# A change to a kernel

A Trainium2 kernel in raw Bass. Each change is traced through the code before it is run; then its result is given, and at the end why.

## The inputs

From the reference program:

~~~python
D_MODEL = 1024
BATCH = 1
SEQ = 256
DEPTH = 2
DEC_BATCH = 8
DEC_SEQ = 1
PAST_LEN = 2048
PAGE_SIZE = 128
POOL_WIDTH = D_MODEL // 2
LRU_WIDTH = D_MODEL - POOL_WIDTH
MIX_WIDTH = POOL_WIDTH + LRU_WIDTH
IN_WIDTH = POOL_WIDTH + 2 * LRU_WIDTH
POOL_WINDOWS = (2, 4, 8, 16)
N_POOL_GROUPS = len(POOL_WINDOWS)
POOL_GROUP_DIM = POOL_WIDTH // N_POOL_GROUPS
POOL_BUF = max(POOL_WINDOWS) - 1
N_LRU_HEADS = 8
LRU_HEAD_DIM = LRU_WIDTH // N_LRU_HEADS
CONV_WIDTH = 4
LRU_C = 8.0
D_FF = 128 * int(round(8 * D_MODEL / 3 / 128))
N_MOD = 9
ALPHA = (2 * DEPTH) ** 0.25
BETA = (8 * DEPTH) ** -0.25
LN_EPS = 1e-5
kernel_name = "hybrid_pool_rglru_macaron_deepnorm_step"
_drawn_inputs = setup_inputs
def setup_inputs(seed: int = 0) -> dict:
    key = jax.random.key(seed)
    ks = jax.random.split(key, 32)
    f32 = jnp.float32
    n = lambda k, s, sc: jax.random.normal(k, s, f32) * sc
    u = jax.random.uniform(ks[20], (DEPTH, LRU_WIDTH), f32, 0.9, 0.999)
    s = u ** (1.0 / LRU_C)
    lam = jnp.log(s) - jnp.log1p(-s)
    return {
        "x_prompt": n(ks[0], (BATCH, SEQ, D_MODEL), 1.0),
        "x_sample": n(ks[1], (DEC_BATCH, DEC_SEQ, D_MODEL), 1.0),
        "state_pool": n(ks[2], (DEPTH, DEC_BATCH, POOL_BUF, POOL_WIDTH), 1.0),
        "state_conv": n(ks[3], (DEPTH, DEC_BATCH, CONV_WIDTH - 1, LRU_WIDTH), 1.0),
        "state_rglru": n(ks[4], (DEPTH, DEC_BATCH, LRU_WIDTH), 0.5),
        "c_prompt": n(ks[5], (BATCH, D_MODEL), 1.0),
        "c_sample": n(ks[6], (DEC_BATCH, D_MODEL), 1.0),
        "w_ada": n(ks[7], (DEPTH, D_MODEL, N_MOD * D_MODEL), 0.1 * D_MODEL ** -0.5),
        "b_ada": n(ks[8], (DEPTH, N_MOD * D_MODEL), 0.01),
        "ffn1_wgu": n(ks[9], (DEPTH, D_MODEL, 2 * D_FF), D_MODEL ** -0.5),
        "ffn1_wdown": n(ks[10], (DEPTH, D_FF, D_MODEL), BETA * D_FF ** -0.5),
        "w_in": n(ks[11], (DEPTH, D_MODEL, IN_WIDTH), D_MODEL ** -0.5),
        "w_out": n(ks[12], (DEPTH, MIX_WIDTH, D_MODEL), BETA * MIX_WIDTH ** -0.5),
        "w_pool": n(ks[13], (DEPTH, N_POOL_GROUPS, POOL_GROUP_DIM, POOL_GROUP_DIM), POOL_GROUP_DIM ** -0.5),
        "pool_scale": 1.0 + n(ks[14], (DEPTH, POOL_WIDTH), 0.1),
        "conv_w": n(ks[15], (DEPTH, CONV_WIDTH, LRU_WIDTH), CONV_WIDTH ** -0.5),
        "conv_b": n(ks[16], (DEPTH, LRU_WIDTH), 0.01),
        "w_rg_a": n(ks[17], (DEPTH, N_LRU_HEADS, LRU_HEAD_DIM, LRU_HEAD_DIM), LRU_HEAD_DIM ** -0.5),
        "b_rg_a": n(ks[18], (DEPTH, LRU_WIDTH), 0.01),
        "w_rg_x": n(ks[19], (DEPTH, N_LRU_HEADS, LRU_HEAD_DIM, LRU_HEAD_DIM), LRU_HEAD_DIM ** -0.5),
        "b_rg_x": n(ks[21], (DEPTH, LRU_WIDTH), 0.01),
        "lru_lambda": lam,
        "ffn2_wgu": n(ks[22], (DEPTH, D_MODEL, 2 * D_FF), D_MODEL ** -0.5),
        "ffn2_wdown": n(ks[23], (DEPTH, D_FF, D_MODEL), BETA * D_FF ** -0.5),
        "ln_g": 1.0 + n(ks[24], (DEPTH, 3, D_MODEL), 0.02),
        "ln_b": n(ks[25], (DEPTH, 3, D_MODEL), 0.02),
    }
def setup_inputs(seed=0):
    import zlib
    import numpy as np
    out = dict(_drawn_inputs(seed))
    spreads = {}
    factors = {'b_rg_a': 26.194, 'b_rg_x': 8.0}
    for name, (base, spread) in spreads.items():
        noise = np.random.default_rng([zlib.crc32(name.encode()), seed]).standard_normal(out[name].shape)
        drawn = base * np.exp(spread * noise) if base else spread * noise
        out[name] = __import__('jax').numpy.asarray(drawn.astype(out[name].dtype))
    for name, factor in factors.items():
        out[name] = (out[name] * factor).astype(out[name].dtype)
    return out
~~~

## The kernel

This version passes the check below. Parts that the changes do not touch are left out, as marked.

~~~python
from contextlib import ExitStack
import concourse.bass as bass
from concourse import mybir
from concourse.alu_op_type import AluOpType as ALU
ACT = mybir.ActivationFunctionType
F32 = mybir.dt.float32
F32R = mybir.dt.float32r
AX_X = mybir.AxisListType.X
P = 128
SLOTS = 3
ADA_SLOTS = 4
WINDOWS = (2, 4, 8, 16)
SIGMOID_AND_TANH, LOG_AND_EXP = 2, 6
class Own:
    def __init__(self, eng, sem):
        self.eng, self.sem, self.n = eng, sem, 0
    def did(self, ins):
        ins.then_inc(self.sem, 1)
        self.n += 1
    def wait(self):
        self.eng.wait_ge(self.sem, self.n)
    def then(self, ins):
        self.did(ins)
        self.wait()
def trunk(nc: bass.Bass, x_prompt, x_sample, state_pool, state_conv, state_rglru, c_prompt, c_sample,
# ... lines 26 to 28 left out
    DEPTH, D, _ = w_in.shape
    TP = x_prompt.shape[1]
    B = x_sample.shape[0]
    T = TP + B
    DT = D // P
    FT = ffn1_wdown.shape[1] // P
    WT = pool_scale.shape[1] // P
    BUF = state_pool.shape[2]
    CW = conv_w.shape[1]
    NMOD = w_ada.shape[2] // D
    HD = w_rg_a.shape[2]
    C = 1 + B
    ALPHA = (2 * DEPTH) ** 0.25
    EPS = 1e-5 / ALPHA ** 2
    LRU_C = 8.0
    assert (DEPTH, TP, B, DT, FT, WT, CW, HD, BUF) == (2, 256, 8, 8, 21, 4, 4, 64, 15)
    UP_UNITS, DOWN_UNITS, IN_UNITS, OUT_UNITS = FT, 12, 6, 6
    UNITS = 2 * (UP_UNITS + DOWN_UNITS) + IN_UNITS + OUT_UNITS
    UP = (0, UP_UNITS + DOWN_UNITS + IN_UNITS + OUT_UNITS)
    DOWN = (UP[0] + UP_UNITS, UP[1] + UP_UNITS)
    IN = DOWN[0] + DOWN_UNITS
    OUT = IN + IN_UNITS
    ALL_UNITS = DEPTH * UNITS
    OUT_PLAN = [(0, 2, 0), (2, 3, 0), (5, 3, 0), (0, 2, 1), (2, 3, 1), (5, 3, 1)]
    def width(g):
        u = g % UNITS
        if OUT <= u < UP[1]:
            return 4 * OUT_PLAN[u - OUT][1] * P
        if DOWN[0] <= u < IN or u >= DOWN[1]:
            return 14 * P
        return 16 * P
    S1, SC1, G1, S2, SC2, G2, S3, SC3, G3 = range(NMOD)
    CHUNKS = 4
    HALVES = 2
    VECTORS = DEPTH * NMOD
    AFTER = {2: 9, 3: 15, 4: 20, 5: 26, 9: 57, 10: 65, 12: 85, 13: 93, 14: 101}
    FIRST_HALF = {AFTER[a]: a for a in AFTER}
    LOAD_BEHIND = {2: (4, 4), 3: (15, 16), 4: (21, 22), 5: (26, 27), 6: (32, 33), 7: (38, 38), 8: (46, 46),
                   9: (50, 51), 10: (63, 64), 11: (71, 72), 12: (82, 83), 13: (91, 92), 14: (99, 100), 15: (107, 108),
                   16: (116, 116), 17: (124, 124)}
    BEHIND = {}
# ... lines 70 to 72 left out
    QUARTER = 2 * P
    SLICE = 4 * P
    SLICES = D // SLICE
    SLICE_TILES = SLICE // P
    PIECES = 2 * HALVES
    N_BIAS = 3
    N_ROWS = 9
    N_HEADS = 5
    STATS = 3 * DEPTH
    HALF = 4 * P
    BLOCKS = ((0, 0), (1, 0), (0, 1), (1, 1))
    MODS = 3 * DT + 2
    HIGHS = 3 * (DT + 1) + 2
    with ExitStack() as ctx:
        def sb(name, shape, dt=F32, c=ctx):
            return c.enter_context(nc.sbuf_tensor(name, shape, dt))
        def sem(name):
            return ctx.enter_context(nc.semaphore(name))
# ... lines 91 to 98 left out
        sqs = sb("sqs", [P, DT, T])
# ... lines 100 to 122 left out
            ys_rows = sb("ys_rows", [B, D], c=c4)
# ... lines 124 to 132 left out
        h_full = sb("h_full", [P, T])
        zsum = sb("zsum", [P, T])
# ... lines 135 to 138 left out
        token_mean = sb("token_mean", [P, 2])
        token_rstd = sb("token_rstd", [P, 2 + B])
# ... lines 141 to 143 left out
        mean_w = sb("mean_w", [P, P])
        shift_w = sb("shift_w", [P, P])
        eps = sb("eps", [P, 1])
# ... lines 147 to 159 left out
        bank = [ctx.enter_context(nc.psum_tensor(f"bank{i}", [P, 512], F32)) for i in range(8)]
        MEAN, VAR = 4, 5
        ROWS = 2
        GATES = ((0, 0, 4), (0, 1, 5), (1, 0, 0), (1, 1, 1), (0, 2, 2), (0, 3, 3), (1, 2, 0), (1, 3, 1))
        def bias_mod(l):
            return pT[:, l, 0:NMOD * DT].rearrange("p (v m) -> p v m", v=NMOD)
        def ln_g_of(l, i):
            return pT[:, l, (NMOD + i) * DT:(NMOD + i + 1) * DT]
        def ln_b_of(l, i):
            return pT[:, l, (NMOD + 3 + i) * DT:(NMOD + 4 + i) * DT]
        def q_of(l, i):
            return qT[:, l, WT * i:WT * (i + 1)]
        def taps_of(l):
            return qT[:, l, WT:5 * WT].rearrange("p (k m) -> p k m", k=CW)
        PSC, CB, BA, BX, LAM = 0, 5, 6, 7, 8
# ... lines 175 to 180 left out
        stored = sem("stored")
        rows_stored = sem("rows_stored")
        y_stored = sem("y_stored")
        norm_landed = sem("norm_landed")
        samples_less_mean = sem("samples_less_mean")
        token_var = sem("token_var")
        y_ready = sem("y_ready")
        sample_steps = sem("sample_steps")
        consts = sem("consts")
        lo_split = sem("lo_split")
        half_split = sem("half_split")
        units_done = sem("units_done")
        tile_done = sem("tile_done")
        gate_read = sem("gate_read")
        up_read = sem("up_read")
        evicted = sem("evicted")
# ... lines 197 to 217 left out
        sums_ready = sem("sums_ready")
        mean_out = sem("mean_out")
        var_out = sem("var_out")
        centred = sem("centred")
        squared = sem("squared")
        mean_squared = sem("mean_squared")
        var_ready = sem("var_ready")
        std_ready = sem("std_ready")
        rstd_ready = sem("rstd_ready")
# ... lines 227 to 253 left out
        fin_copied = sem("fin_copied")
# ... lines 255 to 263 left out
        def ready(eng, g):
            eng.wait_ge(lo_split, g + 1)
        block = ctx.enter_context(nc.Block())
        @block.sync
        def _(sync):
            def load_unit(g):
                l, u, slot = g // UNITS, g % UNITS, g % SLOTS
                if g >= SLOTS:
                    ready(sync, g - SLOTS)
                if u < DOWN[0] or UP[1] <= u < DOWN[1]:
                    f = int(u >= UP[1])
                    half = raw[:, slot].rearrange("p (h k c) -> p h k c", h=2, c=P)
                    for h in range(2):
                        sync.dma_start(half[:, h], gu_view[f][l, h, u - UP[f]]).then_inc(w_landed[slot], 16)
                elif u < IN or u >= DOWN[1]:
                    f = int(u >= DOWN[1])
                    pair, third = divmod(u - DOWN[f], 3)
                    dst = raw[:, slot].rearrange("p (k c) -> p k c", c=2 * P)
                    for a, b in ((0, 4), (4, 7)):
                        sync.dma_start(dst[:, a:b], down_view[f][l, third, pair, :, a:b])\
                            .then_inc(w_landed[slot], 16)
                elif u < OUT:
                    dst = raw[:, slot].rearrange("p (k c) -> p k c", c=2 * P)
                    for k in (0, 4):
                        sync.dma_start(dst[:, k:k + 4], in_view[l, u - IN, :, k:k + 4]).then_inc(w_landed[slot], 16)
                else:
                    m, n, kh = OUT_PLAN[u - OUT]
                    dst = raw[:, slot, 0:4 * n * P].rearrange("p (k c) -> p k c", c=n * P)
                    for k in (0, 2):
                        sync.dma_start(dst[:, k:k + 2],
                                       out_view[l, :, 4 * kh + k:4 * kh + k + 2, m * P:(m + n) * P])\
                            .then_inc(w_landed[slot], 16)
            def load_ada(a, chunks):
                for c in chunks:
                    sync.wait_ge(ada_used, (a - 1) * CHUNKS + c + 1)
                    sync.dma_start(ada_raw[:, c].rearrange("p (k d) -> p k d", d=D), ada_view[a // NMOD, a % NMOD, c])\
                        .then_inc(ada_landed[c], 16)
            def load_slice(i):
                q, v, h = i // PIECES, i // HALVES % 2, i % HALVES
                c, first = i % ADA_SLOTS, v * D + q * SLICE
                if i >= ADA_SLOTS:
                    sync.wait_ge(ada_used, i - ADA_SLOTS + 1)
                sync.dma_start(ada_raw[:, c].rearrange("p (k d) -> p k d", d=SLICE),
                               w_ada[0].rearrange("(h k p) d -> h p k d", h=HALVES, p=P)[h, :, :, first:first + SLICE])\
                    .then_inc(ada_landed[c], 16)
            sync.dma_start(x_rows[:], x_prompt.rearrange("o (a p) d -> p (o a) d", p=P)).then_inc(x_landed, 16)
            load_unit(0)
            load_unit(1)
            for i in range(SLICES * PIECES):
                load_slice(i)
            for g in range(2, ALL_UNITS):
                load_unit(g)
                for a, h in BEHIND.get(g, ()):
                    load_ada(a, (2 * h, 2 * h + 1))
            y_view = y_prompt.rearrange("o (a p) d -> p (o a) d", p=P)
            for i, (a, h) in enumerate(BLOCKS):
                sync.wait_ge(y_ready, i + 1)
                sync.dma_start(y_view[:, a, h * HALF:(h + 1) * HALF], x_rows[:, a, h * HALF:(h + 1) * HALF])\
                    .then_inc(y_stored, 16)
                if i == 1:
                    sync.wait_ge(fin_copied, 2)
                    sync.dma_start(y_sample.rearrange("b o d -> (b o) d"), ys_rows[:]).then_inc(y_stored, 16)
            sync.wait_ge(y_stored, 5 * 16)
        @block.gpsimd
        def _(pool):
            pool.memset(ident[:], 0.0).then_inc(consts, 1)
            pool.memset(mean_w[:], 1.0 / D).then_inc(consts, 1)
            pool.memset(shift_w[:], 1.0 / (4 * P)).then_inc(consts, 1)
            pool.memset(cT[:], 0.0).then_inc(consts, 1)
            pool.memset(eps[:], EPS).then_inc(consts, 1)
            pool.memset(wg[:], 0.0).then_inc(consts, 1)
            for g, w in enumerate(WINDOWS):
# ... lines 336 to 340 left out
            pool.affine_select(out=ident[:], in_=ident[:], compare_op=ALU.not_equal, fill=1.0, base=0,
                               pattern=[[-1, P]], channel_multiplier=1).then_inc(consts, 1)
            def load(l, dst, src):
                pool.dma_start(dst, src).then_inc(param_landed[l], 16)
            lw = lambda a, l: a[l].rearrange("(r c) -> r c", c=P)
            nb, nl = NMOD * DT, 3 * DT
            def load_bias(l):
                for dst, src in ((p_rows[l][0:nb, :], lw(b_ada, l)),
                                 (p_rows[l][nb:nb + nl, :], ln_g[l].rearrange("i (r c) -> (i r) c", c=P)),
                                 (p_rows[l][nb + nl:nb + 2 * nl, :], ln_b[l].rearrange("i (r c) -> (i r) c", c=P))):
                    pool.dma_start(dst, src).then_inc(bias_landed, 16)
            def load_rows(l):
                load(l, q_rows[l][0:WT, :], lw(pool_scale, l))
                load(l, q_rows[l][WT:5 * WT, :], conv_w[l].rearrange("k (r c) -> (k r) c", c=P))
                for i, a in ((5, conv_b), (6, b_rg_a), (7, b_rg_x), (8, lru_lambda)):
                    load(l, q_rows[l][i * WT:(i + 1) * WT, :], lw(a, l))
                load(l, st_rows[l][0:B * BUF, :], state_pool[l].rearrange("b t d -> (b t) d"))
                load(l, r_rows[l][0:B * (CW - 1), :], state_conv[l].rearrange("b t d -> (b t) d"))
                load(l, r_rows[l][24:24 + B, :], state_rglru[l])
            def load_heads(l):
                pool.dma_start(wp[:], w_pool[l].rearrange("g c d -> c g d")).then_inc(heads_landed, 16)
                for k, a in enumerate((w_rg_a, w_rg_x)):
                    for e in range(2):
                        heads = a[l].rearrange("(m e) i j -> e i m j", e=2)[e]
                        pool.dma_start(wg[HD * e:HD * (e + 1), k, :, HD * e:HD * (e + 1)], heads)\
                            .then_inc(heads_landed, 16)
# ... lines 367 to 376 left out
            def finish_x(l, i):
                n = l * 3 + i
                pool.wait_ge(rstd_ready, n + 1)
                if i == 1:
                    pool.wait_ge(x_ready, n * DT)
# ... lines 382 to 404 left out
                    finish_x(l, 2)
            pool.wait_ge(units_done, (DEPTH - 1) * UNITS + DOWN[1] + 1)
            for i, a in enumerate((ln_g, ln_b)):
                pool.dma_start(norm_rows[:, i], a[DEPTH - 1, 2:3].broadcast_to([P, D])).then_inc(norm_landed, 16)
            samples = z[:, :, TP:T]
            pool.wait_ge(samples_less_mean, 1)
            pool.wait_ge(rstd_ready, STATS)
            pool.tensor_tensor(samples, samples, token_rstd[:, 2:2 + B].unsqueeze(1).broadcast_to([P, DT, B]), ALU.mult)\
                .then_inc(sample_steps, 1)
            for i, (a, op) in enumerate(((ln_g_of(DEPTH - 1, 2), ALU.mult), (ln_b_of(DEPTH - 1, 2), ALU.add))):
                pool.wait_ge(sample_steps, i + 1)
                pool.tensor_tensor(samples, samples, a.unsqueeze(2).broadcast_to([P, DT, B]), op)\
                    .then_inc(sample_steps, 1)
            pool.wait_ge(stored, DEPTH * 2 * 16)
            pool.wait_ge(rows_stored, DEPTH * 6 * 16)
        N_CONSTS = 7 + WT + sum(w - 1 for w in WINDOWS)
        @block.tensor
        def _(pe):
            def transpose_rows(out, rows):
                return pe.transpose(out, rows, ident[0:rows.shape[0], 0:rows.shape[0]])
# ... lines 425 to 442 left out
            def product(out, hi, lo, r_hi, r_lo, start, stop, done=None):
                pe.matmul(out, hi, r_hi, start=start, stop=False)
                pe.matmul(out, hi, r_lo, start=False, stop=False)
                mm = pe.matmul(out, lo, r_hi, start=False, stop=stop)
                if stop and done is not None:
                    mm.then_inc(done, 1)
                return mm
            def weight(slot, i):
                return w_hi[:, slot, i * P:(i + 1) * P], w_lo[:, slot, i * P:(i + 1) * P]
            def stat(out, w, src, start, stop):
                return pe.matmul(out[:, 0:T], w[:], src, start=start, stop=stop)
            def vector_half(a, h):
# ... lines 455 to 470 left out
            def vector_whole(a):
                vector_half(a, 0)
                vector_half(a, 1)
            def beside(g):
                if g in FIRST_HALF:
                    vector_half(FIRST_HALF[g], 0)
                if g - 1 in FIRST_HALF:
                    vector_half(FIRST_HALF[g - 1], 1)
            def prepare(l, b0, b1):
                for m in range(WT):
                    transpose_rows(b0[:, m * 120:(m + 1) * 120], st_rows[l][0:B * BUF, m * P:(m + 1) * P])
                for m in range(WT):
                    transpose_rows(b1[:, m * 32:(m + 1) * 32], r_rows[l][:, m * P:(m + 1) * P])
                if l:
                    transpose_rows(b1[:, 128:248], p_rows[l][0:120, :])
                transpose_rows(b1[:, 248:284], q_rows[l][0:36, :]).then_inc(prep_out, 1)
            def products(l, f, k):
                g0 = l * UNITS + UP[f]
                pe.wait_ge(m_ready, l * MODS + f * (DT + 2 + DT) + k + 1)
                for j in range(2):
                    product(bank[2 * j][:, 0:T], *weight((g0 + j) % SLOTS, k), m_hi[:, k], m_lo[:, k],
                            k == 0, k == DT - 1, gate_done)
                    product(bank[2 * j + 1][:, 0:T], *weight((g0 + j) % SLOTS, DT + k), m_hi[:, k], m_lo[:, k],
                            k == 0, k == DT - 1, units_done)
# ... lines 495 to 507 left out
            def keep_busy(b, n):
                for i in range(n):
                    pe.matmul(bank[b][:, 0:P], ident[:], mean_w[:], start=True, stop=True)
# ... lines 511 to 567 left out
            def down_phase(l, f):
                n = l * 3 + 2 * f
                h0_turn = (2 * l + f) * FT
                for pair in range(4):
                    for third in range(3):
                        g = l * UNITS + DOWN[f] + 3 * pair + third
                        ready(pe, g)
                        pe.wait_ge(h_ready, h0_turn + 7 * (third + 1))
                        if third == 0:
                            if pair < 2:
                                pe.wait_ge(up_read, h0_turn + FT - 2 + pair)
                            else:
                                pe.wait_ge(evicted, n * DT + 2 * (pair - 1))
                        for i in range(2):
                            if pair == 3 and third == 2 and i == 1:
                                pe.wait_ge(sums_ready, 2 * l + f + 1)
                                if (l, f) == (DEPTH - 1, 1):
                                    token_sums(MEAN, 6, 0, zsum[:])
                                    token_sums(VAR, 7, 0, sqs[:, 0])
                                else:
                                    stat(bank[MEAN], mean_w, zsum[:], True, False)
                                    stat(bank[VAR], mean_w, sqs[:, 0], True, False)
                            for k in range(7):
                                mm = product(bank[2 * (pair % 2) + i][:, 0:T], *weight(g % SLOTS, 2 * k + i),
                                             h_hi[:, 7 * third + k], h_lo[:, 7 * third + k],
                                             third == 0 and k == 0, third == 2 and k == 6)
                            if pair == 3 and third == 2 and i == 0:
                                mm.then_inc(tile_done, 1)
                        mm.then_inc(units_done, 1)
                        if pair == 2 and third == 0:
                            pe.wait_ge(first_sum, 2 * l + f + 1)
                            stat(bank[MEAN], shift_w, zsum[:], True, True).then_inc(shift_out, 1)
                        beside(g)
            def ffn_stats(l, f):
                n, s = l * 3 + 2 * f, l * 15 + f * 10
                pe.wait_ge(evicted, n * DT + 7)
                stat(bank[MEAN], mean_w, z[:, 6], False, False)
                pe.wait_ge(squared, s + 4)
                stat(bank[VAR], mean_w, sqs[:, 6], False, False)
                pe.wait_ge(evicted, n * DT + 8)
                stat(bank[MEAN], mean_w, z[:, 7], False, True).then_inc(mean_out, 1)
                pe.wait_ge(squared, s + 5)
                stat(bank[VAR], mean_w, sqs[:, 7], False, True).then_inc(var_out, 1)
            def token_sums(b, bs, j, src):
                for a in range(TP // P):
                    pe.matmul(bank[b][:, 3 * a + j:3 * a + j + 1], src[:, a * P:(a + 1) * P], mean_w[:, 0:1],
                              start=True, stop=True)
                return pe.matmul(bank[bs][:, 0:B], mean_w[:], src[:, TP:T], start=j == 0, stop=j == 2)
            def turn_tiles(h):
                for m in range(4):
                    for a in range(TP // P):
                        t = pe.transpose(bank[2 * h + a][:, m * P:(m + 1) * P], z[:, 4 * h + m, a * P:(a + 1) * P],
                                         ident[:])
                t.then_inc(fin_out, 1)
            def last_stats():
                n, s = STATS - 1, DEPTH * 15 - 5
                pe.wait_ge(evicted, n * DT + 6)
                turn_tiles(0)
                pe.wait_ge(evicted, n * DT + 7)
                token_sums(MEAN, 6, 1, z[:, 6])
                pe.wait_ge(squared, s + 4)
                token_sums(VAR, 7, 1, sqs[:, 6])
                pe.wait_ge(evicted, n * DT + 8)
                token_sums(MEAN, 6, 2, z[:, 7]).then_inc(mean_out, 1)
                pe.wait_ge(squared, s + 5)
                token_sums(VAR, 7, 2, sqs[:, 7]).then_inc(var_out, 1)
                turn_tiles(1)
            def mixer_stats(l):
                n, s = l * 3 + 1, l * 15 + 5
                pe.wait_ge(evicted, n * DT + 5)
                stat(bank[MEAN], mean_w, zsum[:], True, False)
                stat(bank[MEAN], mean_w, z[:, 4], False, False)
                pe.wait_ge(evicted, n * DT + 7)
                stat(bank[MEAN], mean_w, z[:, 5], False, False)
                stat(bank[MEAN], mean_w, z[:, 6], False, False)
                pe.wait_ge(evicted, n * DT + 8)
                stat(bank[MEAN], mean_w, z[:, 7], False, True).then_inc(mean_out, 1)
                turn_rows(l)
                for m in range(DT):
                    if m < 2 or m % 2 == 0:
                        pe.wait_ge(squared, s + (m + 1 if m < 2 else 2 + m // 2))
                    mm = stat(bank[VAR], mean_w, sq[:, m], m == 0, m == DT - 1)
                mm.then_inc(var_out, 1)
            def turn_rows(l):
                for m in range(WT):
                    for i, (src, end) in enumerate(((up, BUF + T), (ul, CW - 1 + T), (hs, T))):
                        mm = pe.matmul(bank[ROWS][32 * i:32 * i + 32, m * P:(m + 1) * P],
                                       src[:, m, end - 32:end], ident[:], start=True, stop=True,
                                       tile_position=(0, 32 * i))
                mm.then_inc(rows_out, 1)
            def mixer(l, vector):
                g0 = l * UNITS + IN
# ... lines 660 to 736 left out
        def _(act):
# ... lines 738 to 742 left out
            def split(g):
                if g >= ALL_UNITS:
                    return
                n = width(g)
                act.wait_ge(w_landed[g % SLOTS], (g // SLOTS + 1) * 32)
                if g >= SLOTS:
                    act.wait_ge(units_done, g - 2)
                act.activation(w_hi[:, g % SLOTS, 0:n], raw[:, g % SLOTS, 0:n], ACT.Copy).then_inc(hi_split, 1)
            def square(out, src, ready, count):
                act.wait_ge(ready, count)
                act.activation(out, src, ACT.Square).then_inc(squared, 1)
            def tables(which):
                act.add_instruction(mybir.InstLoadActFuncSet(name=nc.get_next_instruction_name(), ins=[], outs=[], act_func_set_id=which))
            def inverse_root(n, variance):
                act.activation(rstd[:], variance, ACT.Ln, bias=eps[:]).then_inc(std_ready, 1)
                act.wait_ge(std_ready, n + 1)
                act.activation(rstd[:], rstd[:], ACT.Exp, scale=-0.5).then_inc(rstd_ready, 1)
            def deviation(n):
                act.wait_ge(var_ready, n // 3 * 2 + n % 3 // 2 + 1)
                inverse_root(n, rstd[:])
            def last_deviation():
                act.wait_ge(mean_out, STATS)
                act.activation(h_full[:, 0:B], bank[6][:, 0:B], ACT.Square).then_inc(mean_squared, 1)
                act.wait_ge(token_var, 2)
                act.activation(token_rstd[:], token_rstd[:], ACT.Ln, bias=eps[:]).then_inc(std_ready, 1)
                act.wait_ge(std_ready, STATS)
                act.activation(token_rstd[:], token_rstd[:], ACT.Exp, scale=-0.5).then_inc(rstd_ready, 1)
            def mean_square(n):
                act.wait_ge(mean_out, n + 1)
                act.activation(h_full[:], bank[MEAN][:, 0:T], ACT.Square).then_inc(mean_squared, 1)
            def split_quarters(g, quarters):
                n = 4 * P
                act.wait_ge(w_landed[g % SLOTS], (g // SLOTS + 1) * 32)
                if g >= SLOTS:
                    act.wait_ge(units_done, g - 2)
                for q in quarters:
                    o = act.activation(w_hi[:, g % SLOTS, q * n:(q + 1) * n], raw[:, g % SLOTS, q * n:(q + 1) * n], ACT.Copy)
                return o
# ... lines 781 to 798 left out
            def slice_high(q):
                for m in range(SLICE_TILES * q, SLICE_TILES * (q + 1)):
                    act.wait_ge(tile_full, m + 1)
                    act.activation(m_hi[:, m], sq[:, m], ACT.Copy).then_inc(m_hi_done, 1)
                    if q:
                        o = split_quarters(2, (m - SLICE_TILES * q,))
                        if m == DT - 1:
                            o.then_inc(hi_split, 1)
            def up_phase(l, f):
                for n in range(UP_UNITS):
                    g, turn = l * UNITS + UP[f] + n, (2 * l + f) * FT + n
                    if n:
                        split(g + 2)
                    act.wait_ge(gate_done, turn + 1)
                    act.activation(gate_act[:], bank[2 * (n % 3)][:, 0:T], ACT.Silu).then_inc(gate_read, 1)
                    act.wait_ge(up_read, turn + 1)
                    act.activation(h_hi[:, n], h_full[:], ACT.Copy).then_inc(h_hi_done, 1)
# ... lines 816 to 836 left out
            def weigh_x(l, h):
                n = l * 3
                if l and not h:
                    act.wait_ge(x_ready, n * DT)
                for m in range(h * DT // 2, (h + 1) * DT // 2):
                    act.wait_ge(x_scaled, n * DT + m + 1)
                    act.activation(x[:, m], x[:, m], ACT.Identity, bias=ln_b_of(l, 0)[:, m:m + 1],
                                   scale=ln_g_of(l, 0)[:, m:m + 1]).then_inc(x_ready, 1)
            def mixer(l, vector):
# ... lines 846 to 903 left out
                act.activation(s_rows[0:96], bank[ROWS][0:96, :], ACT.Copy).then_inc(rows_ready, 1)
                act.wait_ge(var_out, l * 3 + 2)
                inverse_root(l * 3 + 1, bank[VAR][:, 0:T])
            for m in range(1, DT, 2):
# ... lines 908 to 923 left out
                    high(l + 1, 0)
                    up_phase(l + 1, 0)
            for j in range(2):
                act.wait_ge(fin_out, 3 + j)
                act.activation(ys_rows[:, j * HALF:(j + 1) * HALF], bank[6 + j][0:B, :], ACT.Copy)\
                   .then_inc(fin_copied, 1)
        @block.vector
        def _(dve):
            own = Own(dve, vector_steps)
            dve.wait_ge(consts, N_CONSTS)
            dve.wait_ge(init_out, 1)
            dve.tensor_copy(cT[:, :, 0:C], bank[0][:, 0:DT * C].rearrange("p (m c) -> p m c", c=C))\
               .then_inc(init_read, 1)
# ... lines 937 to 939 left out
            def split(g):
                if g >= ALL_UNITS:
                    return
                n = width(g)
                dve.wait_ge(hi_split, g + 1)
                dve.tensor_tensor(w_lo[:, g % SLOTS, 0:n], raw[:, g % SLOTS, 0:n],
                                  w_hi[:, g % SLOTS, 0:n].bitcast(F32), ALU.subtract).then_inc(lo_split, 1)
            def split_half(g, h):
                t = slice(h * DT // 2, (h + 1) * DT // 2)
                hi, lo, src = (w[:, g % SLOTS].rearrange("p (e k c) -> p e k c", e=2, c=P)[:, :, t]
                               for w in (w_hi, w_lo, raw))
                dve.wait_ge(hi_split, g + 1)
                return dve.tensor_tensor(lo, src, hi.bitcast(F32), ALU.subtract)
            def finish_vector(a):
                l, v = a // NMOD, a % NMOD
                dve.wait_ge(ada_used, (a + 1) * CHUNKS)
                dve.transpose(turned[:], bank[6 + a % 2][:, 0:QUARTER]).then_inc(vector_turned, 1)
                dve.wait_ge(vector_turned, a - 1)
                dve.tensor_tensor(mod[:, v], turned[:].rearrange("p (m c) -> p m c", c=32)[:, :, 0:C],
                                  bias_mod(l)[:, v].unsqueeze(2).broadcast_to([P, DT, C]), ALU.add).then_inc(mod_read, 1)
                if v in (G1, G2, G3):
                    factor = (1.0 if v == G2 else 0.5) / ALPHA
                    dve.wait_ge(mod_read, a - 1)
                    own.did(dve.tensor_scalar(mod[:, v], mod[:, v], factor, factor, ALU.mult, ALU.add))
            def beside(g):
                if g - 2 in FIRST_HALF:
                    finish_vector(FIRST_HALF[g - 2])
            def coefficients(l, i):
                shift, scale = ((S1, SC1), (S2, SC2), (S3, SC3))[i]
                norm = (l, i - 1) if i else (l - 1, 2)
                g, b = (a.unsqueeze(2).broadcast_to([P, DT, C]) for a in (ln_g_of(*norm), ln_b_of(*norm)))
                dve.wait_ge(mod_read, l * NMOD + scale - 1)
                own.wait()
                own.did(dve.tensor_tensor(coef[:, 0], mod[:, scale], g, ALU.mult))
                own.then(dve.tensor_tensor(coef[:, 1], mod[:, scale], b, ALU.mult))
                own.did(dve.tensor_tensor(coef[:, 1], coef[:, 1], mod[:, shift], ALU.add))
            def highs(l, i):
                before = {0: 0, 1: DT + 1, 2: 2 * (DT + 1) + 2, 3: 2 * (DT + 1)}[i]
                return l * HIGHS + before - (1 if l + i else 0)
# ... lines 979 to 991 left out
                def full(m):
                    dve.tensor_scalar(sq[:, m, 0:TP], x[:, m, 0:TP], coef[:, 0, m, 0:1], coef[:, 1, m, 0:1],
                                      ALU.mult, ALU.add).then_inc(tile_full, 1)
                def low(m):
                    dve.wait_ge(m_hi_done, m + 1)
                    dve.tensor_tensor(m_lo[:, m], sq[:, m], m_hi[:, m].bitcast(F32), ALU.subtract)\
                       .then_inc(m_ready, 1)
# ... lines 999 to 1006 left out
            def residual(tiles, gate, base, done):
                own.wait()
                for m, b in tiles:
                    own.did(dve.tensor_tensor(stmp[:, m], bank[b][:, TP:T], mod[:, gate, m, 1:C], ALU.mult))
                    own.did(dve.scalar_tensor_tensor(z[:, m, 0:TP], bank[b][:, 0:TP], mod[:, gate, m, 0:1],
                                                     base[:, m, 0:TP], ALU.mult, ALU.add))
                own.wait()
                for m, b in tiles:
                    dve.tensor_tensor(z[:, m, TP:T], stmp[:, m], base[:, m, TP:T], ALU.add).then_inc(done, 1)
            def wide(a, n):
                return a.unsqueeze(1).broadcast_to([P, n, T])
            def subtract_mean(a):
                t = slice(a, a + 2)
                dve.tensor_tensor(z[:, t, 0:TP], z[:, t, 0:TP],
                                  bank[MEAN][:, 0:TP].unsqueeze(1).broadcast_to([P, 2, TP]), ALU.subtract)\
                   .then_inc(less_mean, 2)
# ... lines 1023 to 1027 left out
                def full(m):
                    dve.scalar_tensor_tensor(sq[:, m, 0:TP], z[:, m, 0:TP], coef[:, 0, m, 0:1], rstd[:, 0:TP],
                                             ALU.mult, ALU.mult).then_inc(scaled, 1)
                def low(m):
                    dve.wait_ge(m_hi_done, first + (m + 2 if m else 1))
                    return dve.scalar_tensor_tensor(m_lo[:, m, 0:TP], sq[:, m, 0:TP], coef[:, 1, m, 0:1],
                                                    m_hi[:, m, 0:TP].bitcast(F32), ALU.add, ALU.subtract)
# ... lines 1035 to 1059 left out
            def negative_lambda(l):
                own.did(dve.tensor_scalar(sp[:, 2], q_of(l, LAM), -1.0, None, ALU.mult))
                own.wait()
                dve.tensor_tensor(sp[:, 3], sp[:, 2], q_of(l, LAM), ALU.min).then_inc(lam_ready, 1)
                dve.wait_ge(lam_ready, l + 1)
# ... lines 1065 to 1079 left out
            def take_bias(l, turned):
                dve.tensor_copy(pT[:, l], turned).then_inc(bias_read, 1)
                dve.wait_ge(bias_read, l + 1)
                scales = bias_mod(l)[:, SC1::SC2 - SC1]
                own.did(dve.tensor_scalar(scales, scales, 1.0, None, ALU.add))
            def take_parameters(l, b1):
                dve.wait_ge(prep_out, l + 1)
                if l:
                    take_bias(l, b1[:, 128:248])
                own.did(dve.tensor_copy(qT[:, l], b1[:, 248:284]))
# ... lines 1090 to 1121 left out
            def down_phase(l, f):
                gate, k, n, s = (G1, G3)[f], 2 * l + f, l * 3 + 2 * f, l * 15 + f * 10
                nxt = (l, 1) if f == 0 else (l + 1, 0)
                for i in range(DOWN_UNITS):
# ... lines 1126 to 1132 left out
                    if i == 2:
# ... lines 1134 to 1136 left out
                        residual([(0, 0), (1, 1)], gate, x, evicted)
                        dve.wait_ge(evicted, n * DT + 2)
                        own.did(dve.tensor_tensor(zsum[:], z[:, 0], z[:, 1], ALU.add))
                    if i == 5:
                        dve.wait_ge(units_done, g + 1)
                        residual([(2, 2), (3, 3)], gate, x, evicted)
                        dve.wait_ge(evicted, n * DT + 4)
                        own.then(dve.tensor_tensor(zsum[:], zsum[:], z[:, 2], ALU.add))
                        dve.tensor_tensor(zsum[:], zsum[:], z[:, 3], ALU.add).then_inc(first_sum, 1)
                    if i == 7:
                        dve.wait_ge(shift_out, k + 1)
                        shift = wide(bank[MEAN][:, 0:T], 2)
                        for a in (0, 2):
                            dve.tensor_tensor(z[:, a:a + 2], z[:, a:a + 2], shift, ALU.subtract).then_inc(centred, 1)
                        for a in (4, 6):
                            own.did(dve.tensor_tensor(z[:, a:a + 2], x[:, a:a + 2], shift, ALU.subtract))
                    if i == 8:
                        dve.wait_ge(units_done, g + 1)
                        residual([(4, 0), (5, 1)], gate, z, evicted)
                        dve.wait_ge(evicted, n * DT + 6)
                        own.did(dve.tensor_tensor(zsum[:], z[:, 4], z[:, 5], ALU.add))
                    if i == 9 and (f == 0 or l + 1 < DEPTH):
                        coefficients(*nxt)
                    if i == 10:
                        dve.wait_ge(squared, s + 3)
                        for a in (2, 4):
                            own.then(dve.tensor_tensor(sqs[:, 0:2], sqs[:, 0:2], sqs[:, a:a + 2], ALU.add))
                        dve.tensor_tensor(sqs[:, 0], sqs[:, 0], sqs[:, 1], ALU.add).then_inc(sums_ready, 1)
                dve.wait_ge(tile_done, l * 7 + f * 6 + 1)
                residual([(6, 2)], gate, z, evicted)
                dve.wait_ge(units_done, l * UNITS + DOWN[f] + DOWN_UNITS)
                residual([(7, 3)], gate, z, evicted)
            def variance(l, i):
                n = l * 3 + i
                dve.wait_ge(mean_squared, n // 3 * 2 + n % 3 // 2 + 1)
                dve.wait_ge(var_out, n + 1)
                dve.tensor_tensor(rstd[:], bank[VAR][:, 0:T], h_full[:], ALU.subtract).then_inc(var_ready, 1)
                own.did(dve.tensor_tensor(z[:, :, TP:T], z[:, :, TP:T],
                                          bank[MEAN][:, TP:T].unsqueeze(1).broadcast_to([P, DT, B]), ALU.subtract))
                subtract_mean(0)
                dve.wait_ge(less_mean, n * DT + 2)
            def mixer(l, vector):
# ... lines 1179 to 1196 left out
                def convolve_samples():
                    taps = cwT.rearrange("p k m -> p m k").unsqueeze(2).broadcast_to([P, WT, B, CW])
                    own.then(dve.tensor_tensor(prod[:], uls[:, l], taps, ALU.mult))
                    own.then(dve.tensor_reduce(small[:], prod[:], AX_X, ALU.add))
                    dve.tensor_tensor(xc[:, :, TP:T], small[:], cbT.unsqueeze(2).broadcast_to([P, WT, B]), ALU.add)\
                       .then_inc(xc_ready, 1)
                def window_sums():
                    own.wait()
                    dve.wait_ge(up_copied, l * 2 + 2)
                    own.then(dve.tensor_tensor(win_a[:, :, 1:TP + BUF], up[:, :, 1:TP + BUF],
                                               up[:, :, 0:TP + BUF - 1], ALU.add))
                    for g, (dst, src) in ((1, (win_b, win_a)), (2, (win_a, win_b)), (3, (win_b, win_a))):
                        w = WINDOWS[g]
                        own.then(dve.tensor_tensor(dst[:, g:WT, w - 1:TP + BUF], src[:, g:WT, w - 1:TP + BUF],
                                                   src[:, g:WT, w // 2 - 1:TP + BUF - w // 2], ALU.add))
# ... lines 1212 to 1305 left out
                residuals((7,))
                dve.wait_ge(mean_out, n + 1)
                dve.wait_ge(evicted, (n + 1) * DT)
                for a, b in ((0, 1), (1, 2), (2, 4), (4, 6), (6, 8)):
                    dve.tensor_tensor(z[:, a:b], z[:, a:b], wide(bank[MEAN][:, 0:T], b - a), ALU.subtract)\
# ... lines 1311 to 1339 left out
            weight_rows, bias_rows = norm_rows[:, 0], norm_rows[:, 1]
            def less_token_mean(a, h):
                c = slice(h * HALF, (h + 1) * HALF)
                dve.wait_ge(fin_out, h + 1)
                own.did(dve.scalar_tensor_tensor(x_rows[:, a, c], bank[2 * h + a][:], token_mean[:, a:a + 1],
                                                 weight_rows[:, c], ALU.subtract, ALU.mult))
            dve.wait_ge(mean_out, n + 1)
            own.then(dve.tensor_reduce(token_mean[:], bank[MEAN][:, 0:6].rearrange("p (a j) -> p a j", j=3), AX_X, ALU.add))
            dve.wait_ge(norm_landed, 32)
            less_token_mean(*BLOCKS[0])
            own.did(dve.tensor_tensor(spare[:], token_mean[:], token_mean[:], ALU.mult))
            dve.wait_ge(var_out, n + 1)
            own.then(dve.tensor_reduce(token_rstd[:, 0:2], bank[VAR][:, 0:6].rearrange("p (a j) -> p a j", j=3), AX_X, ALU.add))
            dve.tensor_tensor(token_rstd[:, 0:2], token_rstd[:, 0:2], spare[:], ALU.subtract).then_inc(token_var, 1)
            dve.wait_ge(mean_squared, 2 * DEPTH)
            dve.tensor_tensor(token_rstd[:, 2:2 + B], bank[7][:, 0:B], h_full[:, 0:B], ALU.subtract).then_inc(token_var, 1)
            less_token_mean(*BLOCKS[1])
            dve.tensor_tensor(z[:, :, TP:T], z[:, :, TP:T], bank[6][:, 0:B].unsqueeze(1).broadcast_to([P, DT, B]),
                              ALU.subtract).then_inc(samples_less_mean, 1)
            less_token_mean(*BLOCKS[2])
            less_token_mean(*BLOCKS[3])
            own.wait()
            dve.wait_ge(rstd_ready, n + 1)
            for a, h in BLOCKS:
                c = slice(h * HALF, (h + 1) * HALF)
                dve.scalar_tensor_tensor(x_rows[:, a, c], x_rows[:, a, c], token_rstd[:, a:a + 1], bias_rows[:, c],
                                         ALU.mult, ALU.add).then_inc(y_ready, 1)
_INS = ['x_prompt', 'x_sample', 'state_pool', 'state_conv', 'state_rglru', 'c_prompt', 'c_sample', 'w_ada', 'b_ada',
        'ffn1_wgu', 'ffn1_wdown', 'w_in', 'w_out', 'w_pool', 'pool_scale', 'conv_w', 'conv_b', 'w_rg_a', 'b_rg_a',
        'w_rg_x', 'b_rg_x', 'lru_lambda', 'ffn2_wgu', 'ffn2_wdown', 'ln_g', 'ln_b']
def kernel(**inputs):
# ... lines 1371 to 1381 left out
    for name in _INS:
        a = _np.ascontiguousarray(inputs[name])
        arrays[f"in_{name}_dram"] = a
        args.append(nc.dram_tensor(f"in_{name}_dram", a.shape, _mybir.dt.from_np(a.dtype), kind="ExternalInput").ap())
    for i, shape in enumerate(outs):
        args.append(nc.dram_tensor(f"out_{i}_dram", shape, _mybir.dt.float32, kind="ExternalOutput").ap())
# ... lines 1388 to 1391 left out
~~~

## The check

Each version is built for the chip and then run in the instruction-level simulator with its race detector on. The run must end, and the outputs must be finite and agree with the reference within bounds. A version can fail by a data race, a semaphore race, a deadlock, NaN or inf, wrong values, a read of memory that it has not written, or a refusal by the build. The simulator fills memory that was never written with NaN and refuses most reads of bytes that still belong to an earlier tile. The race detector takes semaphore waits and drains, with what follows from them, as order. Queue order serves between TensorE's matmuls and transposes, except in the row-tile case below; on another engine it does not order a compute instruction's write after an earlier compute instruction's read, whatever the distance. It also counts as data races, when nothing orders them, two engines on one PSUM bank and 32-partition quadrant, reads included; two matmuls from different row tiles of one tiling mode into one bank and quadrant; and two Pool instructions in which different Q7 cores both read or both write the same 16 partitions, the cores being counted from each operand's start partition. A wait on an engine's compute instruction covers its earlier compute instructions. Most reads of SBUF or PSUM bytes last written under another tensor's name are refused, padding included.

## Change 1, to the kernel above

~~~diff
--- before.py
+++ after.py
@@ -184,6 +184,11 @@
         norm_landed = sem("norm_landed")
         samples_less_mean = sem("samples_less_mean")
         token_var = sem("token_var")
+        last_sum = sem("last_sum")
+        sample_out = sem("sample_out")
+        sample_var = sem("sample_var")
+        sample_std = sem("sample_std")
+        sample_rstd = sem("sample_rstd")
         y_ready = sem("y_ready")
         sample_steps = sem("sample_steps")
         consts = sem("consts")
@@ -320,9 +325,6 @@
                 sync.wait_ge(y_ready, i + 1)
                 sync.dma_start(y_view[:, a, h * HALF:(h + 1) * HALF], x_rows[:, a, h * HALF:(h + 1) * HALF])\
                     .then_inc(y_stored, 16)
-                if i == 1:
-                    sync.wait_ge(fin_copied, 2)
-                    sync.dma_start(y_sample.rearrange("b o d -> (b o) d"), ys_rows[:]).then_inc(y_stored, 16)
             sync.wait_ge(y_stored, 5 * 16)
         @block.gpsimd
         def _(pool):
@@ -408,7 +410,7 @@
                 pool.dma_start(norm_rows[:, i], a[DEPTH - 1, 2:3].broadcast_to([P, D])).then_inc(norm_landed, 16)
             samples = z[:, :, TP:T]
             pool.wait_ge(samples_less_mean, 1)
-            pool.wait_ge(rstd_ready, STATS)
+            pool.wait_ge(sample_rstd, 1)
             pool.tensor_tensor(samples, samples, token_rstd[:, 2:2 + B].unsqueeze(1).broadcast_to([P, DT, B]), ALU.mult)\
                 .then_inc(sample_steps, 1)
             for i, (a, op) in enumerate(((ln_g_of(DEPTH - 1, 2), ALU.mult), (ln_b_of(DEPTH - 1, 2), ALU.add))):
@@ -579,14 +581,10 @@
                             else:
                                 pe.wait_ge(evicted, n * DT + 2 * (pair - 1))
                         for i in range(2):
-                            if pair == 3 and third == 2 and i == 1:
+                            if pair == 3 and third == 2 and i == 1 and (l, f) != (DEPTH - 1, 1):
                                 pe.wait_ge(sums_ready, 2 * l + f + 1)
-                                if (l, f) == (DEPTH - 1, 1):
-                                    token_sums(MEAN, 6, 0, zsum[:])
-                                    token_sums(VAR, 7, 0, sqs[:, 0])
-                                else:
-                                    stat(bank[MEAN], mean_w, zsum[:], True, False)
-                                    stat(bank[VAR], mean_w, sqs[:, 0], True, False)
+                                stat(bank[MEAN], mean_w, zsum[:], True, False)
+                                stat(bank[VAR], mean_w, sqs[:, 0], True, False)
                             for k in range(7):
                                 mm = product(bank[2 * (pair % 2) + i][:, 0:T], *weight(g % SLOTS, 2 * k + i),
                                              h_hi[:, 7 * third + k], h_lo[:, 7 * third + k],
@@ -608,11 +606,15 @@
                 stat(bank[MEAN], mean_w, z[:, 7], False, True).then_inc(mean_out, 1)
                 pe.wait_ge(squared, s + 5)
                 stat(bank[VAR], mean_w, sqs[:, 7], False, True).then_inc(var_out, 1)
-            def token_sums(b, bs, j, src):
+            def token_sums(b, j, src):
                 for a in range(TP // P):
-                    pe.matmul(bank[b][:, 3 * a + j:3 * a + j + 1], src[:, a * P:(a + 1) * P], mean_w[:, 0:1],
-                              start=True, stop=True)
-                return pe.matmul(bank[bs][:, 0:B], mean_w[:], src[:, TP:T], start=j == 0, stop=j == 2)
+                    mm = pe.matmul(bank[b][:, 2 * a + j:2 * a + j + 1], src[:, a * P:(a + 1) * P], mean_w[:, 0:1],
+                                   start=True, stop=True)
+                return mm
+            def sample_sums(b, parts):
+                for j, src in enumerate(parts):
+                    mm = pe.matmul(bank[b][:, 0:B], mean_w[:], src[:, TP:T], start=j == 0, stop=j == 1)
+                return mm
             def turn_tiles(h):
                 for m in range(4):
                     for a in range(TP // P):
@@ -621,17 +623,18 @@
                 t.then_inc(fin_out, 1)
             def last_stats():
                 n, s = STATS - 1, DEPTH * 15 - 5
-                pe.wait_ge(evicted, n * DT + 6)
+                pe.wait_ge(last_sum, 1)
+                token_sums(MEAN, 0, zsum[:])
                 turn_tiles(0)
-                pe.wait_ge(evicted, n * DT + 7)
-                token_sums(MEAN, 6, 1, z[:, 6])
-                pe.wait_ge(squared, s + 4)
-                token_sums(VAR, 7, 1, sqs[:, 6])
                 pe.wait_ge(evicted, n * DT + 8)
-                token_sums(MEAN, 6, 2, z[:, 7]).then_inc(mean_out, 1)
+                token_sums(MEAN, 1, z[:, 7]).then_inc(mean_out, 1)
+                turn_tiles(1)
+                pe.wait_ge(last_sum, 2)
+                token_sums(VAR, 0, sqs[:, 0])
                 pe.wait_ge(squared, s + 5)
-                token_sums(VAR, 7, 2, sqs[:, 7]).then_inc(var_out, 1)
-                turn_tiles(1)
+                token_sums(VAR, 1, sqs[:, 7]).then_inc(var_out, 1)
+                sample_sums(6, (zsum[:], z[:, 7])).then_inc(sample_out, 1)
+                sample_sums(7, (sqs[:, 0], sqs[:, 7])).then_inc(sample_out, 1)
             def mixer_stats(l):
                 n, s = l * 3 + 1, l * 15 + 5
                 pe.wait_ge(evicted, n * DT + 5)
@@ -761,12 +764,17 @@
                 act.wait_ge(var_ready, n // 3 * 2 + n % 3 // 2 + 1)
                 inverse_root(n, rstd[:])
             def last_deviation():
-                act.wait_ge(mean_out, STATS)
+                prompt, samples = token_rstd[:, 0:2], token_rstd[:, 2:2 + B]
+                act.wait_ge(token_var, 1)
+                act.activation(prompt, prompt, ACT.Ln, bias=eps[:]).then_inc(std_ready, 1)
+                act.wait_ge(std_ready, STATS)
+                act.activation(prompt, prompt, ACT.Exp, scale=-0.5).then_inc(rstd_ready, 1)
+                act.wait_ge(sample_out, 2)
                 act.activation(h_full[:, 0:B], bank[6][:, 0:B], ACT.Square).then_inc(mean_squared, 1)
-                act.wait_ge(token_var, 2)
-                act.activation(token_rstd[:], token_rstd[:], ACT.Ln, bias=eps[:]).then_inc(std_ready, 1)
-                act.wait_ge(std_ready, STATS)
-                act.activation(token_rstd[:], token_rstd[:], ACT.Exp, scale=-0.5).then_inc(rstd_ready, 1)
+                act.wait_ge(sample_var, 1)
+                act.activation(samples, samples, ACT.Ln, bias=eps[:]).then_inc(sample_std, 1)
+                act.wait_ge(sample_std, 1)
+                act.activation(samples, samples, ACT.Exp, scale=-0.5).then_inc(sample_rstd, 1)
             def mean_square(n):
                 act.wait_ge(mean_out, n + 1)
                 act.activation(h_full[:], bank[MEAN][:, 0:T], ACT.Square).then_inc(mean_squared, 1)
@@ -927,6 +935,8 @@
                 act.wait_ge(fin_out, 3 + j)
                 act.activation(ys_rows[:, j * HALF:(j + 1) * HALF], bank[6 + j][0:B, :], ACT.Copy)\
                    .then_inc(fin_copied, 1)
+            act.wait_ge(fin_copied, 2)
+            act.dma_start(y_sample.rearrange("b o d -> (b o) d"), ys_rows[:]).then_inc(y_stored, 16)
         @block.vector
         def _(dve):
             own = Own(dve, vector_steps)
@@ -1164,6 +1174,12 @@
                         dve.tensor_tensor(sqs[:, 0], sqs[:, 0], sqs[:, 1], ALU.add).then_inc(sums_ready, 1)
                 dve.wait_ge(tile_done, l * 7 + f * 6 + 1)
                 residual([(6, 2)], gate, z, evicted)
+                if (l, f) == (DEPTH - 1, 1):
+                    dve.wait_ge(evicted, n * DT + 7)
+                    dve.tensor_tensor(zsum[:], zsum[:], z[:, 6], ALU.add).then_inc(last_sum, 1)
+                    dve.wait_ge(squared, s + 4)
+                    dve.wait_ge(sums_ready, 2 * DEPTH)
+                    dve.tensor_tensor(sqs[:, 0], sqs[:, 0], sqs[:, 6], ALU.add).then_inc(last_sum, 1)
                 dve.wait_ge(units_done, l * UNITS + DOWN[f] + DOWN_UNITS)
                 residual([(7, 3)], gate, z, evicted)
             def variance(l, i):
@@ -1344,20 +1360,20 @@
                 own.did(dve.scalar_tensor_tensor(x_rows[:, a, c], bank[2 * h + a][:], token_mean[:, a:a + 1],
                                                  weight_rows[:, c], ALU.subtract, ALU.mult))
             dve.wait_ge(mean_out, n + 1)
-            own.then(dve.tensor_reduce(token_mean[:], bank[MEAN][:, 0:6].rearrange("p (a j) -> p a j", j=3), AX_X, ALU.add))
+            own.then(dve.tensor_reduce(token_mean[:], bank[MEAN][:, 0:4].rearrange("p (a j) -> p a j", j=2), AX_X, ALU.add))
             dve.wait_ge(norm_landed, 32)
-            less_token_mean(*BLOCKS[0])
+            for block in BLOCKS[0:3]:
+                less_token_mean(*block)
             own.did(dve.tensor_tensor(spare[:], token_mean[:], token_mean[:], ALU.mult))
             dve.wait_ge(var_out, n + 1)
-            own.then(dve.tensor_reduce(token_rstd[:, 0:2], bank[VAR][:, 0:6].rearrange("p (a j) -> p a j", j=3), AX_X, ALU.add))
+            own.then(dve.tensor_reduce(token_rstd[:, 0:2], bank[VAR][:, 0:4].rearrange("p (a j) -> p a j", j=2), AX_X, ALU.add))
             dve.tensor_tensor(token_rstd[:, 0:2], token_rstd[:, 0:2], spare[:], ALU.subtract).then_inc(token_var, 1)
-            dve.wait_ge(mean_squared, 2 * DEPTH)
-            dve.tensor_tensor(token_rstd[:, 2:2 + B], bank[7][:, 0:B], h_full[:, 0:B], ALU.subtract).then_inc(token_var, 1)
-            less_token_mean(*BLOCKS[1])
+            less_token_mean(*BLOCKS[3])
+            dve.wait_ge(sample_out, 2)
             dve.tensor_tensor(z[:, :, TP:T], z[:, :, TP:T], bank[6][:, 0:B].unsqueeze(1).broadcast_to([P, DT, B]),
                               ALU.subtract).then_inc(samples_less_mean, 1)
-            less_token_mean(*BLOCKS[2])
-            less_token_mean(*BLOCKS[3])
+            dve.wait_ge(mean_squared, 2 * DEPTH)
+            dve.tensor_tensor(token_rstd[:, 2:2 + B], bank[7][:, 0:B], h_full[:, 0:B], ALU.subtract).then_inc(sample_var, 1)
             own.wait()
             dve.wait_ge(rstd_ready, n + 1)
             for a, h in BLOCKS:
~~~

### Trace

1. The diff, hunk by hunk.
- Five new semaphores: `last_sum`, `sample_out`, `sample_var`, `sample_std`, `sample_rstd`.
- Sync: the `y_sample` store and its `fin_copied` wait leave the block loop.
- Pool: the read of `token_rstd[:, 2:2+B]` now waits on `sample_rstd >= 1`.
- PE `down_phase`: the early sums are dropped for (l, f) = (1, 1), together with the `sums_ready` wait.
- PE `token_sums`: two columns per token block, no sample matmul. The new `sample_sums` writes `bank[6]` and `bank[7]`, columns 0:8.
- PE `last_stats`: reordered; waits on `last_sum`, increments `sample_out`.
- ACT `last_deviation`: split into a prompt half and a sample half. The Square of `bank[6]` follows `sample_out >= 2`.
- ACT tail: issues the `y_sample` DMA after `fin_copied >= 2`.
- DVE `down_phase`: at (1, 1) adds `z[:, 6]` into `zsum` and `sqs[:, 6]` into `sqs[:, 0]`.
- DVE tail: reduces over 4 columns, reorders the `less_token_mean` blocks, and reads `bank[6]` then `bank[7]`.

2. The new DVE adds, with n = 5, s = 25, k = 3. Is `zsum` complete and free when `zsum + z[:, 6]` runs?
- The writer at i == 8 is `own.did(zsum = z4 + z5)`. `residual([(6, 2)])` opens with `own.wait()`, which covers it.
- `z[:, 6]` is covered by `evicted >= 47`: 46 after tiles 4 and 5, 47 after tile 6.
- The earlier PE read of `zsum`, the `shift_w` stat, is covered by `shift_out >= 4` at i == 7.
- `sqs[:, 0]` is last written at i == 10 with `sums_ready`. The wait for `2 * DEPTH` = 4 equals the old PE value 2·1+1+1 = 4.
- `squared >= 29` is the count the old PE code used for `sqs[:, 6]`.

All operands are in SBUF from partition 0, and each hazard has a semaphore.

3. Can `squared >= 29` on DVE close a cycle? The ACT lines that square tile 6 are left out. In the printed lines, `evicted` reaches 47 before DVE makes this wait, and `ffn_stats` waits on `s + 4` before `evicted + 8`. DVE's own `split` calls for the last units come earlier in its queue. No cycle shows.

4. PE `last_stats`.
- `last_sum >= 1` implies `evicted >= 47`, so `turn_tiles(0)` may read z tiles 0..3. Its targets are banks 0 and 1, last read by the residual of tiles 4 and 5 (count 46).
- `turn_tiles(1)` follows `evicted >= 48` and writes banks 2 and 3, which residuals 6 and 7 read before that count.
- Columns written: a=0 gives 0 and 1, a=1 gives 2 and 3. The rearrange `j=2` over 0:4 pairs them per block.
- Each matmul has `start=True` on a single column, and nothing accumulates there.
- `bank[MEAN]`'s DVE read of `shift` precedes the `last_sum` increment on DVE, and a wait on that instruction covers earlier ones.
- The sums cover tiles 4+5+6, then 7, the same terms as before. The variance covers tiles 0..6, then 7.
- `last_sum` is incremented twice, by DVE only, and is waited on at 1 and 2.

The prompt statistics are consistent.

5. Bank use while PE continues. After `mean_out`, DVE reads bank 4 while PE writes banks 2, 3, 5, 6 and 7. DVE reads banks 0 and 1 after `fin_out >= 1`, banks 2 and 3 after `fin_out >= 2`, and bank 5 after `var_out >= 6`. These are distinct banks. `sample_sums` opens each group with `start=j == 0` and closes it at j == 1, in separate banks. The writes to banks 6 and 7 move later than before, behind waits on later DVE instructions, so earlier DVE readers of those banks remain covered.

6. Prompt half of `last_deviation`.
- `token_var` now gets one increment and ACT waits for 1.
- `std_ready` goes from 5 to 6 = STATS on the Ln, and `rstd_ready` reaches 6 on the Exp.
- DVE waits on `rstd_ready >= 6` before reading `token_rstd[:, a:a+1]`.
- DVE's write of `token_rstd[:, 2:10]` touches other SBUF bytes than ACT's `[:, 0:2]`.
- `spare` is written by `own.did`, and the `own.then` on the reduce waits for it before the subtract.

The counts agree.

7. `bank[6]` readers, old order. ACT did `activation(h_full[:, 0:B], bank[6][:, 0:B], ACT.Square).then_inc(mean_squared, 1)`. DVE ran `wait_ge(mean_squared, 2 * DEPTH)` first, and only afterwards `tensor_tensor(z[:, :, TP:T], ..., bank[6][:, 0:B]...)`. That wait put the DVE read after the ACT read.

8. `bank[6]` readers, new order. Is anything left between the two reads?
- ACT: `wait_ge(sample_out, 2)`, then the Square of `bank[6][:, 0:B]`.
- DVE: `wait_ge(sample_out, 2)`, then the subtract reading `bank[6][:, 0:B]`. The `mean_squared >= 4` wait comes only after it.
- DVE's waits before that read are `mean_out`, `norm_landed`, `fin_out`, `var_out`, its own steps and `sample_out`. None is raised by the Square, or by anything that follows from it: PE's `sample_out` increments precede the Square, which waits on them.
- In the other direction, ACT's waits before the Square are `token_var >= 1`, `std_ready` and `sample_out`. `token_var` comes from a DVE instruction issued before the `bank[6]` subtract, so it does not cover it. `samples_less_mean` is waited on by Pool only.

Both reads span 128 partitions, so all four quadrants of bank 6 are shared. The Trainium skill, "PSUM — Partial Sum Buffer", states that two engines on one bank and quadrant collide, ScalarE read against VectorE read included. The check counts this pair as a data race, and no wait orders it on any schedule.

9. Remaining sample path.
- DVE's read of `bank[7]` and `h_full` follows `sample_out >= 2` and `mean_squared >= 4`.
- ACT's Ln waits on `sample_var`, and the Exp waits on `sample_std`.
- Pool waits on `samples_less_mean` and `sample_rstd`.
- PE's read of `z[:, 7, TP:T]` in `sample_sums` precedes DVE's write through `sample_out`.
- The PE lines that raise `fin_out` to 3 and 4 are left out.

These steps are chained.

10. The `y_sample` store. ACT is an HWDGE issuing queue, the source `ys_rows` is in SBUF, and `fin_copied >= 2` covers both copies. `y_stored` still collects 4·16 + 16 = 80, and the only wait is for the full 80, which every completion is needed to meet. This move holds.

11. Weighing. The semaphore counts match, no cycle appears in the printed lines, and the sums keep their terms. The one fault is in step 8: moving the `bank[6]` subtract ahead of `wait_ge(mean_squared, 2 * DEPTH)` leaves the ScalarE Square and the VectorE subtract unordered on one PSUM bank, both released by the same `sample_out` count. The missing order does not depend on the schedule. The run is expected to fail with a data race on `bank[6]`.

Verdict before the run: it fails with a data race (chance of passing: 4 in 100).

### Result

The version failed with a data race.

~~~text
PsumBankConflict: PSUM bank conflict (core 0): Activation READ(bank6) and the earlier DVE READ(bank6) both use PSUM bank 6, partitions 0-31, and nothing orders them: the earlier instruction is DVE instruction #923 and engine Activation is only synchronized with DVE instructions through #921.
Prior Instruction I-12441 : DVE TensorTensor wait:S[sample_out]>=2 out=[dt.float32@z_set+256:[[2112, 128], [264, 8], [1, 8]]] in=[dt.float32@z_set+256:[[2112, 128], [264, 8], [1, 8]], dt.float32@bank6_set:[[512, 128], [0, 8], [1, 8]]] op=AluOpType.subtract  update:S[samples_less_mean]++1
Current Instruction I-10570 : ACT Activation wait:S[sample_out]>=2 out=[dt.float32@h_full_set:[[264, 128], [1, 8]]] in=[dt.float32@bank6_set:[[512, 128], [1, 8]], 0, 1, 0] func=ActivationFunctionType.Square  update:S[mean_squared]++1
~~~

## Trying a fix

Step 8 found it. The message pairs DVE instruction #923, the `bank[6]` subtract that raises `samples_less_mean`, with the ScalarE `Square`; both wait only for `sample_out` at 2, and Activation knows DVE through #921. The repair needs the wait on `mean_squared` before the subtract.

~~~diff
--- before.py
+++ after.py
@@ -1371,7 +1371,7 @@
             less_token_mean(*BLOCKS[3])
             dve.wait_ge(sample_out, 2)
+            dve.wait_ge(mean_squared, 2 * DEPTH)
             dve.tensor_tensor(z[:, :, TP:T], z[:, :, TP:T], bank[6][:, 0:B].unsqueeze(1).broadcast_to([P, DT, B]),
                               ALU.subtract).then_inc(samples_less_mean, 1)
-            dve.wait_ge(mean_squared, 2 * DEPTH)
             dve.tensor_tensor(token_rstd[:, 2:2 + B], bank[7][:, 0:B], h_full[:, 0:B], ALU.subtract).then_inc(sample_var, 1)
             own.wait()
~~~

The fourth `mean_squared` increment is the `Square` itself, so the subtract now follows the ScalarE read of `bank[6]`. No cycle arises: the `Square` needs `token_var` at 1, raised earlier on DVE, and `sample_out` at 2 from PE. The `bank[7]` read stays behind the same wait, and no count changes. The remaining risk is a second fault hidden by the first, likely in the left-out PE tail that reuses banks 6 and 7. Chance of passing: 92 in 100.

The patched version passed the check.

The run confirms that the moved wait clears the reported race and leaves no deadlock; the patched version was not run on a chip. The patch cures the fault and gives up the overlap of the two `bank[6]` reads. "both wait only for `sample_out` at 2" is too narrow: `last_deviation` also has `act.wait_ge(token_var, 1)` ahead of the Square. A wait on `samples_less_mean` before the Square, in place of the moved wait, would also order the two reads; both together would deadlock, each instruction waiting for the other.

## Why change 1 failed

Two engines may not read one PSUM bank and 32-partition quadrant unordered. The rule comes from the check, and the Trainium skill, "PSUM — Partial Sum Buffer", agrees. Before the change, the `mean_squared` wait stood before the VectorE read. A chip would be exposed too: by that page, overlapping reads raise `PSUM_COLLISION` (status 1004) and can return wrong data; the failing version was not run on one.

The trace in hindsight. Step 8 decided it, and it holds. Step 3 leaned on the left-out ScalarE lines that square tile 6, and step 9 on the left-out TensorE lines that raise `fin_out` to 3 and 4; step 5's cover for earlier readers of banks 6 and 7 was argued without every such reader printed. The patched version differs only in the moved wait and passed, which settles those doubts for the simulator.

To carry over. When a change reorders a VectorE read of a PSUM bank that ScalarE also reads, list the waits that stood before it and check that one still covers the other reader's instruction, or that the other reader waits, directly or through what follows, for the VectorE read. A wait that both share on the producing matmul does not order the two readers.
